# A change to a kernel

A Trainium2 kernel in raw Bass. Each change is traced through the code before it is run; then its result is given, and at the end why.

## The inputs

From the reference program:

~~~python
D_MODEL = 1024
BATCH = 1
SEQ = 256
DEPTH = 4
N_MIXERS = 3
PLE_DIM = 256
D_FF = 2816
EPS = 1e-6
HG_HEADS = 8
HG_DK = D_MODEL // HG_HEADS
HG_DV = D_MODEL // HG_HEADS
HG_CHUNK = 64
ML_HEADS = 4
ML_DQK = D_MODEL // 2 // ML_HEADS
ML_DV = D_MODEL // ML_HEADS
ML_CHUNK = 64
ML_GATE_CAP = 15.0
SW_HEADS = 16
SW_KV_HEADS = 4
SW_GROUP = SW_HEADS // SW_KV_HEADS
SW_HD = 64
WINDOW = 128
SW_BLOCK = 128
N_A = (DEPTH + 2) // 3
N_B = (DEPTH + 1) // 3
N_C = DEPTH // 3
DEPTH_2 = 1
HEAD_DIM = 64
BRANCH_WIDTH = D_MODEL // 2
A_GROUPS = ((128, 1), (512, 4), (2048, 16))
A_HEADS = BRANCH_WIDTH // HEAD_DIM
B_HEADS = BRANCH_WIDTH // HEAD_DIM
B_KV_HEADS = B_HEADS // 4
M_HEADS = 4
M_HEAD_DIM = BRANCH_WIDTH // M_HEADS
N_MEM = 256
GRID_W = 64
ROPE_THETA = 10000.0
Q_BLOCK = 128
NORM_EPS = 1e-6
NEG_INF = -1e30
N_BRANCHES = 3
A_QKV = 3 * len(A_GROUPS) * A_HEADS * HEAD_DIM
B_Q = B_HEADS * HEAD_DIM
B_KV = B_KV_HEADS * HEAD_DIM
M_Q = M_HEADS * M_HEAD_DIM
def setup_inputs(seed=0):
    out = dict(first_inputs(seed))
    for name, value in second_inputs(seed + 1).items():
        if name != "x":
            out[name + "_2"] = value
    return out
def setup_inputs(seed=0):
    import zlib
    import numpy as np
    out = dict(_drawn_inputs(seed))
    spreads = {}
    factors = {'hg_g_norm': 3.362,
     'ml_norm': 6.156,
     'sw_q_norm': 8.0,
     'sw_k_norm': 8.0,
     'sw_sinks': 117.573,
     'b_merge_2': 3.172,
     'q_norm_2': 3.883,
     'k_norm_2': 14.668,
     'g_mem_2': 9.524,
     'w_br_a_2': 3.67,
     'g_post_2': 5.481}
    for name, (base, spread) in spreads.items():
        noise = np.random.default_rng([zlib.crc32(name.encode()), seed]).standard_normal(out[name].shape)
        drawn = base * np.exp(spread * noise) if base else spread * noise
        out[name] = __import__('jax').numpy.asarray(drawn.astype(out[name].dtype))
    for name, factor in factors.items():
        out[name] = (out[name] * factor).astype(out[name].dtype)
    return out
~~~

## The kernel

This version passes the check below. Parts that the changes do not touch are left out, as marked.

~~~python
from contextlib import ExitStack
import numpy as np
import concourse.bass as bass
from concourse import mybir
F32 = mybir.dt.float32
F32R = mybir.dt.float32r
U8 = mybir.dt.uint8
ALU = mybir.AluOpType
ACT = mybir.ActivationFunctionType
AX_X = mybir.AxisListType.X
P = 128
T = 256
# ... lines 13 to 38 left out
SPLIT = 3
BANKS = 4
# ... lines 41 to 135 left out
    for half in range(2):
# ... lines 137 to 267 left out
def build(nc, phases, x_t, p_t, mem_t, weights, smalls_d, post_rows, c_common, c_levels, c_swa, c_second, out):
    begin = starts(phases)
    NU = begin[-1]["units"]
    with ExitStack() as ctx:
# ... lines 272 to 294 left out
        S = sb("scratch", [P, 18176])
# ... lines 296 to 312 left out
        weights_used = sem("weights_used")
        bank_read = sem("bank_read")
# ... lines 315 to 356 left out
        def bank(e, ring=BANKS):
            return ps[:, e % ring, :]
        def pair_of(e, ring=BANKS):
            return bank(e, ring).rearrange("p (c t) -> p c t", c=2)
# ... lines 361 to 514 left out
        ATT = "scores bias exp probs turned pt out taken"
# ... lines 516 to 586 left out
        def _(pe):
# ... lines 588 to 592 left out
            def project(n, e, a, operand_ready=None, by=1, ring=BANKS, besides={}, order=range(KC)):
                pe.wait_ge(weights_split, n + 1)
                pe.wait_ge(bank_read, e + 1 + BANKS - ring)
                for place, k in enumerate(order):
                    if place in besides:
                        besides[place]()
                    if operand_ready:
                        pe.wait_ge(operand_ready[0], operand_ready[1] + place // by + 1)
                    for half in range(2):
                        wc = slice(k * 256 + half * P, k * 256 + (half + 1) * P)
                        for j, (l, r) in enumerate(passes(n % SPLIT, a, k, wc, slice(0, T), True)):
                            last = nc.tensor.matmul(bank(e, ring)[:, half * T:(half + 1) * T], l, r,
                                                    start=(place == 0 and j == 0 and half == 0),
                                                    stop=(place == KC - 1 and j == 2), skip_group_check=True)
                last.then_inc(weights_used, 1)
            def project_tokens(n, e, a, ring=BANKS, besides={}, operand_ready=None, second_bank=None, first_block=None):
                pe.wait_ge(weights_split, n + 1)
                pe.wait_ge(bank_read, e + 1 + BANKS - ring)
                for b in range(TB):
                    for k in range(KC):
                        if k % 2 == 0 and 4 * b + k // 2 in besides:
                            besides[4 * b + k // 2]()
# ... lines 615 to 617 left out
                        for j, (l, r) in enumerate(passes(n % SPLIT, a, k, wc, slice(b * P, (b + 1) * P), False)):
                            o = bank(e, ring) if b == 0 or second_bank is None else ps[:, second_bank, :]
# ... lines 620 to 659 left out
            def ffn(i):
                n0, e0, h0 = at(i, "units"), at(i, "banks"), at(i, "hidden")
                x0 = KC * i
                def up(j, operand_ready=None, parts=False):
# ... lines 664 to 666 left out
                    for k in range(KC):
# ... lines 668 to 671 left out
                        for half in range(2):
                            wc = slice(k * 256 + half * P, k * 256 + (half + 1) * P)
                            o = ps[:, up_bank(i, j) + half, :]
                            nc.tensor.matmul(o, w_hi[:, w, wc], both(XG[2][:, k]), start=(k == 0), stop=False,
                                             skip_group_check=True)
                            last = nc.tensor.matmul(o[:, T:2 * T], w_lo[:, w, wc], XG[0][:, k, :], start=False,
                                                    stop=(k == KC - 1), skip_group_check=True)
                    last.then_inc(weights_used, 1)
                def up_in_rows(j):
# ... lines 681 to 683 left out
                    for k in range(KC):
                        for half in range(2):
                            wc = slice(k * 256 + half * P, k * 256 + (half + 1) * P)
                            nc.tensor.matmul(ps[:, up_bank(i, j) + half, :], w_hi[:, w, wc], both(XG[2][:, k]),
                                             start=(k == 0), stop=False, skip_group_check=True)
                    pe.wait_ge(weights_split, n0 + j + 1)
                    for k in range(KC):
                        for half in range(2):
                            wc = slice(k * 256 + half * P, k * 256 + (half + 1) * P)
                            last = nc.tensor.matmul(ps[:, up_bank(i, j) + half, T:2 * T], w_lo[:, w, wc], XG[0][:, k, :],
# ... lines 694 to 745 left out
            def ple(i):
# ... lines 747 to 750 left out
                project(n0 + 1, e0, XG, (xg_ready, x0), besides={6: lambda: norm_sums(i)}, order=arrival(i))
                project(n0 + 2, e0 + 1, XG)
                project(n0 + 3, e0 + 2, XG)
                pe.wait_ge(rstd_ready, i + 1)
                if phases[i + 1:i + 2] == [("second", 0)]:
                    pe.wait_ge(own[i + 1]["memrs"], 1)
                    project(n0 + 4, e0 + 3, XG)
# ... lines 758 to 761 left out
                for half in range(2):
                    if half:
                        pe.wait_ge(bank_read, e0 + 2 + 5)
                    for k in range(KC):
                        wc = slice(k * 256 + half * P, k * 256 + (half + 1) * P)
                        for j, (l, r) in enumerate(passes(n % SPLIT, XG, k, wc, slice(0, T), True)):
# ... lines 768 to 771 left out
            def mixer_head(i):
                n0, e0 = at(i, "units"), at(i, "banks")
                project(n0, e0, XG, (xg_ready, KC * i), order=arrival(i))
                project(n0 + 1, e0 + 1, XG)
                norm_sums(i)
                project(n0 + 2, e0 + 2, XG)
                token_columns(i)
                project(n0 + 3, e0 + 3, XG)
            def w_out(i, n, e):
                for u in range(4):
                    project(n + u, e + u, MO, (mo_ready, 4 * rcols(i)) if u == 0 else None, by=2)
            def w_out_by_halves(i, n, e):
# ... lines 784 to 800 left out
                for u in range(2, 4):
                    project(n + u, e + u, MO)
            def hg(i):
# ... lines 804 to 806 left out
                for u in range(4, 8):
                    project(n0 + u, e0 + u, XG)
# ... lines 809 to 870 left out
                project_tokens(n0 + 8, e0 + 8, XG, ring=2)
                diagonal()
                level(0)
                project_tokens(n0 + 9, e0 + 9, XG, ring=2)
                level(1)
                project_tokens(n0 + 10, e0 + 10, XG, ring=2, besides={4: lambda: level(2)})
                project_tokens(n0 + 11, e0 + 11, XG, ring=2, besides={2: lambda: level(3)})
                level(4)
                project(n0 + 12, e0 + 12, XG, ring=2, besides={4: lambda: level(5)})
                project(n0 + 13, e0 + 13, XG, ring=2, besides={2: lambda: level(6), 6: across})
                project(n0 + 14, e0 + 14, XG, ring=2,
                        besides={2: outputs, 3: lambda: both_sums(0), 6: lambda: both_sums(2)})
                project(n0 + 15, e0 + 15, XG, ring=2)
                pe.wait_ge(m["logs"], 4)
                w_out_by_halves(i, n0 + 16, e0 + 16)
            def ml(i):
# ... lines 887 to 894 left out
                for u in range(4, 8):
                    project_tokens(n0 + u, e0 + u, XG)
# ... lines 897 to 939 left out
                for u in range(8, 12):
                    project(n0 + u, e0 + u, XG)
                w_out(i, n0 + 12, e0 + 12)
            def group_steps(g0, groups):
# ... lines 944 to 952 left out
                def turn(g):
                    if g >= len(groups):
                        return
                    pe.wait_ge(att["probs"], g0 + g + 1)
# ... lines 957 to 975 left out
            def attention(g0, groups, bufs):
# ... lines 977 to 996 left out
                def turn(g):
                    G = groups[g]
                    pe.wait_ge(att["probs"], g0 + g + 1)
# ... lines 1000 to 1006 left out
                def values(g):
                    pe.wait_ge(att["pt"], g0 + g + 1)
                    if g >= 2:
                        pe.wait_ge(att["taken"], g0 + g - 1)
                    for r, col, vs in groups[g]["values"]:
                        for j, (v, block_) in enumerate(vs):
                            last = nc.tensor.matmul(ps[r, 6 + g % 2, col:col + P], v,
                                                    PT[g % 2][:, block_ * P:(block_ + 1) * P],
                                                    start=(j == 0), stop=(j == len(vs) - 1))
                    last.then_inc(att["out"], 1)
                return scores, turn, values
            def sw(i):
                m = own[i]
                n0, e0 = at(i, "units"), at(i, "banks")
                def sums(p):
                    pe.wait_ge(m["sq"], p + 1)
                    nc.tensor.matmul(ps[:, 4 + p % 4, :], halves,
                                     SW_SQ[:, 2 * (p % 4):2 * (p % 4) + 2].rearrange("p c t -> p (c t)"),
                                     start=True, stop=True).then_inc(m["sums"], 1)
                mixer_head(i)
                for p in range(4):
                    sums(p)
                project(n0 + 4, e0 + 4, XG)
                groups = quad_groups(SW_QK, SW_QK[:, 8:10], SW_V, 4, True)
                for G in groups:
                    G["ready"] = (m["qk"], 2 + G["quad"])
                scores, turn, values = attention(att_before(i), groups, ATT_SW)
                def first_scores():
                    pe.wait_ge(m["rs"], 4)
                    pe.wait_ge(phase_consts, 16)
                    scores(0)
                    sums(4)
                pe.wait_ge(bank_read, e0 + 4 + 4)
                project_tokens(n0 + 5, e0 + 5, XG, besides={5: first_scores, 6: lambda: scores(1)})
                pe.wait_ge(bank_read, e0 + 6 + 4)
                for g in range(7):
                    scores(g + 2)
                    turn(g)
                    if g:
                        values(g - 1)
                pe.wait_ge(att["exp"], att_before(i) + 8)
                project(n0 + 6, e0 + 6, MO, (mo_ready, 4 * rcols(i)), by=2,
                        besides={1: lambda: turn(7), 3: lambda: values(6), 4: lambda: values(7)})
                for u in range(1, 4):
                    project(n0 + 6 + u, e0 + 6 + u, MO)
            def banks_clear(g):
                for what in ("bias", "exp", "pt", "taken"):
                    pe.wait_ge(att[what], g)
            def second(i):
                m = own[i]
                n0, e0 = at(i, "units"), at(i, "banks")
                project(n0, e0, MO, (m["memready"], 0))
                project(n0 + 1, e0 + 1, MO)
                norm_sums(i)
                pe.wait_ge(m["memrs"], 1)
                for b in range(TB):
                    last = nc.tensor.matmul(ps[:, 4, T + b:T + b + 1], SE_RMEM[0:1, b * P:(b + 1) * P], ones[0:1, 0:1],
                                            start=True, stop=True)
                last.then_inc(m["memcols"], 1)
                project_tokens(n0 + 2, e0 + 2, MO)
                token_columns(i)
                project_tokens(n0 + 3, e0 + 3, MO)
                project(n0 + 4, e0 + 4, XG, (xg_ready, KC * i))
                project(n0 + 5, e0 + 5, XG)
                project(n0 + 6, e0 + 6, XG)
                def flat(v):
                    return v.rearrange("p c t -> p (c t)")
                def b_sums():
                    for p in range(3):
                        pe.wait_ge(m["sq"], p + 1)
                        n = SE_B[p].shape[1]
                        nc.tensor.matmul(ps[:, 5 + p, 0:n * T], halves, flat(SE_SQ[:, 2 * p:2 * p + n]),
                                         start=True, stop=True).then_inc(m["sums"], 1)
                    for b in range(TB):
                        last = nc.tensor.transpose(ps[:, 4, b * P:(b + 1) * P], SE_KVB[:, 1, b * P:(b + 1) * P], ident)
                    last.then_inc(m["vturn"], 1)
                def b_rotations():
                    for p in range(3):
                        pe.wait_ge(m["x"], p + 1)
                        n = SE_B[p].shape[1]
# ... lines 1087 to 1093 stand in the diff
                for half in range(2):
                    u0 = 9 + 9 * half
                    groups = dilated_groups(0) if half else first
                    scores, turn, values = group_steps(att_before(i, 2 * half), groups)
                    if not half:
                        scores(0)
                    first_scores = group_steps(att_before(i, 2 + half), dilated_groups(half))[0]
                    for u in range(9):
                        n, e = n0 + u0 + u, e0 + u0 + u
                        if u < 6:
                            project(n, e, XG, ring=2, besides={2: b_rotations} if u + half == 0 else {})
                        else:
                            project_tokens(n, e, XG, ring=2)
                        if u == 7:
                            pe.wait_ge(m["roped"], 9 + 6 * half)
                            first_scores(0)
                        values(u - 1)
                        turn(u)
                        scores(u + 1)
                scores, turn, values = group_steps(att_before(i, 3), dilated_groups(1))
                for u in range(6):
                    project(n0 + 27 + u, e0 + 27 + u, XG, ring=2)
                    values(u - 1)
                    turn(u)
                    scores(u + 1)
                n, e = n0 + 33, e0 + 33
                pe.wait_ge(att["bias"], att_before(i, 4))
                for br in range(3):
                    for u in range(4):
                        if br == 0 and u == 1:
                            pe.wait_ge(bank_read, e0 + 33 + 4)
                        project(n + u, e + u, XG)
                    if br == 0:
                        banks_clear(att_before(i, 4))
                    pe.wait_ge(m["mlo"], br + 1)
                    rows(n + 4, MO, 4 * (br % 2), True, False, cleared=(m["merged"], 4 * br - 3, 1) if br else None)
                    rows(n + 5, MO, 4 * (br % 2) + 2, False, True, finished=m["rows"])
                    n, e = n + 6, e + 4
                def turn_x(u):
                    pe.wait_ge(m["merged"], 9 + u)
                    for c in (2 * u, 2 * u + 1):
                        for r in range(RES):
                            cols = slice(r // 2 * T + c % 2 * P, r // 2 * T + (c % 2 + 1) * P)
                            last = nc.tensor.matmul(ps[head_half(r), 4 + u, cols], token_order(x[:, c])[:, r], ident,
                                                    start=True, stop=True)
                    last.then_inc(m["turned"], 1)
                project_tokens(n, e, XG, operand_ready=m["low"], besides={1: lambda: turn_x(0), 2: lambda: turn_x(1)})
                project_tokens(n + 1, e + 1, XG)
                project_tokens(n + 2, e + 2, XG)
                pe.wait_ge(bank_read, e + 5)
                project_tokens(n + 3, e + 3, XG, second_bank=e % BANKS, first_block=m["block"])
                turn_x(2)
                turn_x(3)
            pe.wait_ge(idle_operand, 1)
            for _ in range(IDLE_STEPS):
                nc.tensor.matmul(ps[:, 7, 0:T], rstd[:, 0:P], rstd[:], start=True, stop=True)
            for i, (kind, _) in enumerate(phases):
                XG, MO = operands(i)
                {"ffn": ffn, "ple": ple, "hg": hg, "ml": ml, "sw": sw, "second": second}[kind](i)
        @block.scalar
        def _(act):
            def high(m):
                if m >= NU:
                    return
                act.wait_ge(raw_full[m % RAW], 16 * (m // RAW + 1))
                if m >= SPLIT:
                    act.wait_ge(weights_used, m + 1 - SPLIT)
                nc.scalar.copy(w_hi[:, m % SPLIT, :], raw[:, m % RAW, :]).then_inc(weights_hi, 1)
            def norm(i, early, besides=None):
                if phases[i][0] == "second":
                    act.wait_ge(own[i]["xfinal"], 1)
                else:
                    act.wait_ge(x_updated, KC * (i + 1))
                nc.scalar.activation(SQ, x[:], ACT.Square).then_inc(squares_ready, 1)
                if i == 0:
                    high(SPLIT - 1)
                high(early)
                if besides:
                    besides()
                act.wait_ge(sums_ready, i + 1)
                sums = norm_bank(i)[:, 0:T]
                nc.scalar.activation(rstd[:], sums, ACT.Ln, bias=EPSB, scale=1.0 / D_MODEL).then_inc(act_chain, 1)
                chain[0] += 1
                act.wait_ge(act_chain, chain[0])
                nc.scalar.activation(rstd[:], rstd[:], ACT.Exp, scale=-0.5).then_inc(rstd_ready, 1)
            chain = [0]
            def link(ins):
                chain[0] += 1
                ins.then_inc(act_chain, 1)
                act.wait_ge(act_chain, chain[0])
            def ffn(i):
                n0, e0, h0 = at(i, "units"), at(i, "banks"), at(i, "hidden")
                def small(j):
                    act.wait_ge(weights_used, n0 + j + 1)
# ... lines 1188 to 1394 left out
            def attention(g0, groups, bufs):
                PR, PT = bufs
                def exps(g):
# ... lines 1398 to 1406 left out
                    logits = ps[:, b0:b0 + 2, :].rearrange("p b t -> p (b t)")
                    for s in range(G["slots"]):
                        part = slice(s * G["width"] + G["k0"], (s + 1) * G["width"])
                        last = nc.scalar.activation(PR[g % len(PR)][:, part], logits[:, part], ACT.Exp, bias=t[:, 4 + s:5 + s], scale=G["scale"],
# ... lines 1411 to 1562 left out
        def _(dve):
# ... lines 1564 to 1569 left out
            def low(m):
                if m >= NU:
                    return
                dve.wait_ge(weights_hi, m + 1)
                V.tensor_tensor(w_lo[:, m % SPLIT, :], raw[:, m % RAW, :], w_hi[:, m % SPLIT, :].bitcast(F32),
                                ALU.subtract).then_inc(weights_split, 1)
# ... lines 1576 to 1583 left out
            def norm(i, early, besides=None):
# ... lines 1585 to 1589 left out
                if besides:
                    besides()
# ... lines 1592 to 1618 left out
            def scale(n, e, dst, ring=BANKS):
                dve.wait_ge(weights_used, n + 1)
                V.tensor_tensor(dst, pair(e % ring, True), row(rstd[:], 2), ALU.mult).then_inc(bank_read, 1)
            def scale_tokens(n, e, dst, col, ring=BANKS):
                dve.wait_ge(weights_used, n + 1)
                for b in range(TB):
                    ins = V.tensor_scalar(dst[:, b], pair(e % ring, True)[:, b], rcol[:, col + b:col + b + 1], None,
# ... lines 1626 to 1808 left out
            def hg(i):
# ... lines 1810 to 1872 left out
                def tokens(u):
                    scale_tokens(n0 + u, e0 + u, HG_V[:, :, 256 * (u - 8):256 * (u - 7)], 0, ring=2)
                def gate(u):
                    scale(n0 + 12 + u, e0 + 12 + u, HG_GATE[:, 2 * u:2 * u + 2], ring=2)
# ... lines 1877 to 2002 left out
            def group_steps(g0, groups, place):
                def stats(g):
                    return tiny[:, 32 * (g % 3):32 * (g % 3) + 32]
                def logits(g):
                    if g >= len(groups):
                        return
                    G, t = groups[g], stats(g)
                    n = G["slots"]
                    src = ps[:, 3:5, :].rearrange("p b t -> p (b t)").rearrange("p (s k) -> p s k", s=n)
                    dve.wait_ge(att["scores"], g0 + g + 1)
                    if "masked" in G:
                        dve.wait_ge(att["turned"], g0 + g)
                        masked = SE_P.rearrange("p (s k) -> p s k", s=n)
                        mask = SE_MASK[:, G["n"], :].unsqueeze(1).broadcast_to([P, n, 512])
                        link(V.tensor_tensor(masked, src, mask, ALU.add))
                        src = masked
                    link(V.tensor_reduce(t[:, 0:n], src, AX_X, ALU.max))
                    V.tensor_scalar(t[:, 4:4 + n], t[:, 0:n], -G["scale"], None, ALU.mult).then_inc(att["bias"], 1)
                def probs(g):
                    if g >= len(groups):
                        return
                    G, t = groups[g], stats(g)
                    n, w = G["slots"], G["width"]
                    dve.wait_ge(att["exp"], g0 + g + 1)
                    link(V.reciprocal(t[:, 16:16 + n], t[:, 8:8 + n]))
                    for s in range(n):
                        p = SE_P[:, s * w:(s + 1) * w]
                        ins = V.tensor_scalar(p, p, t[:, 16 + s:17 + s], None, ALU.mult)
                    ins.then_inc(att["probs"], 1)
# ... lines 2032 to 2037 left out
                return logits, probs, take
            def attention(g0, groups, bufs, out):
                PR = bufs[0]
                def logits(g):
                    if g >= len(groups):
                        return
                    G = groups[g]
                    t = tiny[:, 32 * (g % 3):32 * (g % 3) + 32]
                    n, w, k0 = G["slots"], G["width"], G["k0"]
                    dve.wait_ge(att["scores"], g0 + g + 1)
                    b0 = 2 * ((g + 1) % 2) if g else 6
                    src = ps[:, b0:b0 + 2, :].rearrange("p b t -> p (b t)")[:, 0:n * w]
                    src = src.rearrange("p (s k) -> p s k", k=w)[:, :, k0:]
                    link(V.tensor_reduce(t[:, 0:n], src, AX_X, ALU.max))
                    two_keys = smalls[:, S_SINK + 8 * (G["quad"] // 2):S_SINK + 8 * (G["quad"] // 2) + 8]
                    j = 2 * (G["quad"] % 2)
                    sink = two_keys.rearrange("p (b a) -> p b a", b=2)[:, :, j:j + 2]
                    mx, sx = (t[:, c:c + 4].rearrange("p (b a) -> p b a", b=2) for c in (0, 12))
                    link(V.scalar_tensor_tensor(mx, sink, 1.0 / G["scale"], mx, ALU.mult, ALU.max))
                    V.scalar_tensor_tensor(sx, sink, 1.0 / G["scale"], mx, ALU.mult, ALU.subtract)
                    V.tensor_scalar(t[:, 4:4 + n], t[:, 0:n], -G["scale"], None, ALU.mult).then_inc(att["bias"], 1)
                def probs(g):
                    G = groups[g]
                    t = tiny[:, 32 * (g % 3):32 * (g % 3) + 32]
                    n, w, k0 = G["slots"], G["width"], G["k0"]
                    dve.wait_ge(att["exp"], g0 + g + 1)
                    link(V.tensor_tensor(t[:, 8:8 + n], t[:, 8:8 + n], t[:, 12:12 + n], ALU.add))
                    link(V.reciprocal(t[:, 16:16 + n], t[:, 8:8 + n]))
                    for s in range(n):
                        p = PR[g % len(PR)][:, s * w + k0:(s + 1) * w]
                        ins = V.tensor_scalar(p, p, t[:, 16 + s:17 + s], None, ALU.mult)
                    ins.then_inc(att["probs"], 1)
# ... lines 2070 to 2073 left out
                return logits, probs, take
# ... lines 2075 to 2078 left out
            def sw(i):
# ... lines 2080 to 2095 left out
                logits, probs, take = attention(
# ... lines 2097 to 2102 left out
                logits(0)
                logits(1)
                scale_tokens(n0 + 5, e0 + 5, SW_V, 0)
                probs(0)
                roots(4)
                logits(2)
                for g in range(1, 7):
                    probs(g)
                    logits(g + 2)
# ... lines 2112 to 2114 left out
                probs(7)
# ... lines 2116 to 2122 left out
            def second(i):
# ... lines 2124 to 2126 left out
                sum_chunks(SQ, SQ_SUM).then_inc(square_sum, 1)
                low(n0 + 2)
                low(n0 + SPLIT)
                second_lows[0]()
                dve.wait_ge(m["memrs"], 1)
                for u in range(2):
                    dve.wait_ge(weights_used, n0 + u + 1)
                    V.tensor_tensor(SE_KM[:, 2 * u:2 * u + 2], pair(e0 + u), row(SE_RMEM, 2), ALU.mult).then_inc(bank_read, 1)
                    if u:
                        low(n0 + u + SPLIT)
                dve.wait_ge(m["memcols"], 1)
                link(V.tensor_copy(rcol[:, 2:4], ps[:, 4, T:T + 2]))
                for u in range(2, 4):
                    if u == 3:
                        dve.wait_ge(rstd_ready, i + 1)
                        columns(i)
                    scale_tokens(n0 + u, e0 + u, SE_VM[:, :, 256 * (u - 2):256 * (u - 1)], 2)
                    low(n0 + u + SPLIT)
                for p, dst in enumerate((SE_B[0], SE_B[1], SE_KVB)):
                    scale(n0 + 4 + p, e0 + 4 + p, dst)
                    low(n0 + 4 + p + SPLIT)
                dve.wait_ge(m["vturn"], 1)
                V.tensor_copy(SE_VB, ps[:, 4, 0:T].rearrange("p (b f) -> p b f", b=TB))
                scale(n0 + 7, e0 + 7, SE_QM[:, 0:2])
                for p in range(3):
                    dve.wait_ge(m["rs"], p + 1)
                    normalise(SE_B[p], gain(S_BN, p // 2), SE_SQ[:, 2 * p:2 * p + SE_B[p].shape[1]], m["x"])
                low(n0 + 7 + SPLIT)
                scale(n0 + 8, e0 + 8, SE_QM[:, 2:4])
                low(n0 + 8 + SPLIT)
                dve.wait_ge(second_consts, 16)
                def rope(r, src, dst):
                    V.tensor_tensor(dst, src, row(COS, 2), ALU.mult)
                    dve.wait_ge(m["swapped"], 64 * (r - 2))
                    link(V.tensor_tensor(SE_Z, SE_Z, row(SIN, 2), ALU.mult))
                    V.tensor_tensor(dst, dst, SE_Z, ALU.add).then_inc(m["roped"], 1)
                Z = [SE_O[:, 2 * p:2 * p + SE_B[p].shape[1]] for p in range(3)]
                def rope_sines():
                    for p in range(3):
                        dve.wait_ge(m["rot"], p + 1)
                        n = SE_B[p].shape[1]
                        V.tensor_tensor(Z[p], pair(5 + p, True)[:, 0:n], row(SIN2, n), ALU.mult)
                def rope_rest(p):
                    if p == 0:
                        dve.wait_ge(m["x"], 3)
                    v = SE_B[p]
                    link(V.tensor_tensor(v, v, row(COS2, v.shape[1]), ALU.mult))
                    V.tensor_tensor(v, v, Z[p], ALU.add).then_inc(m["roped"], 1)
                def place(G):
                    cs, n = (slice(4 + 2 * G["quad"], 6 + 2 * G["quad"]), 2) if "quad" in G else (slice(8, 12), 4)
                    return SE_O[:, cs, G["n"] * P:(G["n"] + 1) * P], slice(0, P), n
                def place_a(half):
                    return lambda G: (SE_O[:, 2 * half + G["hp"]:2 * half + G["hp"] + 1, G["n"] * P:(G["n"] + 1) * P],
                                      slice(0, P), 1)
                for half in range(2):
                    u0 = 9 + 9 * half
                    QA, KA, VA = SE_A[half]
                    if half:
                        logits, probs, take = group_steps(att_before(i, 2), dilated_groups(0), place_a(0))
                    else:
                        logits, probs, take = group_steps(att_before(i, 0), memory_and_b(), place)
                    next_logits, next_probs, _ = group_steps(att_before(i, 2 + half), dilated_groups(half), None)
                    if not half:
                        logits(0)
                        rope_sines()
                        probs(0)
                    for u in range(9):
                        n, e = n0 + u0 + u, e0 + u0 + u
                        if u < 6:
                            scale(n, e, SE_X[u % 2], ring=2)
                        else:
                            scale_tokens(n, e, VA[:, :, 256 * (u - 6):256 * (u - 5)], 0, ring=2)
                        if 0 < u < 7:
                            dst = (QA if u < 4 else KA)[:, 2 * ((u - 1) % 3):2 * ((u - 1) % 3) + 2]
                            rope(3 + 6 * half + u - 1, SE_X[(u - 1) % 2], dst)
                        take(u - 1)
                        logits(u + 1)
                        if u == 0 and not half:
                            rope_rest(0)
                            rope_rest(1)
# ... lines 2207 to 2214 stand in the diff
                    s = 4 * (br % 2)
                    dve.wait_ge(m["mhi"], br + 1)
                    c = 4 * BRANCHES[br]
                    V.tensor_tensor(mo_lo[:, s:s + 4], SE_O[:, c:c + 4], mo_hi[:, s:s + 4].bitcast(F32),
                                    ALU.subtract).then_inc(m["mlo"], 1)
                logits, probs, take = group_steps(att_before(i, 3), dilated_groups(1), place_a(1))
                for u in range(6):
                    t = SE_GATE[u % 2]
# ... lines 2223 to 2230 stand in the diff
                    if u in (2, 4):
                        fill(u // 2 - 1)
                n, e = n0 + 33, e0 + 33
                xg_hi, xg_lo, _ = operands(i)[0]
                def merged_low(u):
                    dve.wait_ge(m["high"], u + 1)
                    V.tensor_tensor(xg_lo[:, 2 * u:2 * u + 2], SE_MERGED[:, 2 * u:2 * u + 2],
                                    xg_hi[:, 2 * u:2 * u + 2].bitcast(F32), ALU.subtract).then_inc(m["low"], 1)
                for br in range(3):
                    for u in range(4):
                        low(n + u + SPLIT)
                        if br:
                            dve.wait_ge(m["merged"], 4 * (br - 1) + u + 1)
                        scale(n + u, e + u, SE_GATES[:, 2 * u:2 * u + 2])
                        if br == 1 and u == 0:
                            fill(2)
                    if br < 2:
                        low(n + 4 + SPLIT)
                    for u in range(4):
                        t, two = SE_GATES[:, 2 * u:2 * u + 2], SE_MERGED[:, 2 * u:2 * u + 2]
                        dve.wait_ge(m["merge"], 4 * br + u + 1)
                        dve.wait_ge(*((m["rows"], 3 * br + u + 1) if u < 3 else (weights_used, n + 6)))
                        if br == 0:
                            V.tensor_tensor(two, t, pair(4 + u, True), ALU.mult).then_inc(m["merged"], 1)
                        else:
                            link(V.tensor_tensor(t, t, pair(4 + u, True), ALU.mult))
                            V.tensor_tensor(two, two, t, ALU.add).then_inc(m["merged"], 1)
                        if br == 2 and u:
                            merged_low(u - 1)
                    if br == 2:
                        merged_low(3)
                        low(n + 4 + SPLIT)
                    low(n + 5 + SPLIT)
                    n, e = n + 6, e + 4
                dve.wait_ge(m["post"], 16)
                for u in range(3):
                    cols = slice(256 * u, 256 * (u + 1))
                    dve.wait_ge(m["fsq"], u + 1)
                    V.tensor_tensor(SE_Y[:, :, cols], pair(e + u), SE_POST[:, cols].unsqueeze(1).broadcast_to([P, TB, T]),
                                    ALU.mult).then_inc(bank_read, 1)
                    low(n + u + SPLIT)
                dve.wait_ge(m["fsq"], 4)
                V.tensor_tensor(SE_Y[:, 0, 768:1024], pair(e + 3)[:, 0], SE_POST[:, 768:1024], ALU.mult)
                dve.wait_ge(m["fsq"], 5)
                V.tensor_reduce(SE_YR, SE_YSUM, AX_X, ALU.add).then_inc(m["fin"], 1)
                V.tensor_tensor(SE_Y[:, 1, 768:1024], pair(e)[:, 1], SE_POST[:, 768:1024], ALU.mult).then_inc(bank_read, 1)
                dve.wait_ge(m["frs"], 1)
                link(V.reciprocal(SE_YR, SE_YR))
                dve.wait_ge(bank_read, e + 3 + 5)
                for half in range(2):
                    dve.wait_ge(m["turned"], 2 * half + 2)
                    for b in range(TB):
                        y = SE_Y[:, b, 512 * half:512 * (half + 1)].rearrange("p (u f) -> p u f", u=2)
                        turned = ps[:, 4 + 2 * half:6 + 2 * half, b * T:(b + 1) * T]
                        V.scalar_tensor_tensor(y, y, SE_YR[:, b:b + 1], turned, ALU.mult, ALU.add).then_inc(out_ready, 1)
            V.memset(rstd[:], 0.0).then_inc(idle_operand, 1)
            V.memset(eps[:], EPS).then_inc(eps_ready, 1)
            V.memset(rcol[:], 0.0).then_inc(bank_read, 4)
            half = UNIT // 2
            dve.wait_ge(first_hi, 1)
            V.tensor_tensor(w_lo[:, 0, 0:half], raw[:, 0, 0:half], w_hi[:, 0, 0:half].bitcast(F32),
                            ALU.subtract).then_inc(first_split, 1)
            dve.wait_ge(x_loaded, 32)
            next_operand(-1, 0, 4)
            dve.wait_ge(weights_hi, 1)
            V.tensor_tensor(w_lo[:, 0, half:], raw[:, 0, half:], w_hi[:, 0, half:].bitcast(F32),
                            ALU.subtract).then_inc(weights_split, 1)
            dve.wait_ge(x_rest, 16)
            next_operand(-1, 4, 4)
            for i in range(1, SPLIT - 1):
                low(i)
            for i, (kind, _) in enumerate(phases):
                mo_hi, mo_lo, _ = operands(i)[1]
                {"ffn": ffn, "ple": ple, "hg": hg, "ml": ml, "sw": sw, "second": second}[kind](i)
            if phases[-1][0] != "second":
                link(V.memset(eps[:], EPS))
                V.memset(eps[:], EPS).then_inc(out_ready, 4)
INS = ["x_t", "p_t", "mem_t", "weights", "smalls", "post_rows", "c_common", "c_levels", "c_swa", "c_second"]
def kernel(**inputs):
    import concourse.bacc as bacc
# ... lines 2311 to 2324 left out
~~~

## The check

Each version is built for the chip and then run in the instruction-level simulator with its race detector on. The run must end, and the outputs must be finite and agree with the reference within bounds. A version can fail by a data race, a semaphore race, a deadlock, NaN or inf, wrong values, a read of memory that it has not written, or a refusal by the build. The simulator fills memory that was never written with NaN and refuses most reads of bytes that still belong to an earlier tile. The race detector takes semaphore waits and drains, with what follows from them, as order. Queue order serves between TensorE's matmuls and transposes, except in the row-tile case below; on another engine it does not order a compute instruction's write after an earlier compute instruction's read, whatever the distance. It also counts as data races, when nothing orders them, two engines on one PSUM bank and 32-partition quadrant, reads included; two matmuls from different row tiles of one tiling mode into one bank and quadrant; and two Pool instructions in which different Q7 cores both read or both write the same 16 partitions, the cores being counted from each operand's start partition. A wait on an engine's compute instruction covers its earlier compute instructions. Most reads of SBUF or PSUM bytes last written under another tensor's name are refused, padding included.

## Change 1, to the kernel above

~~~diff
--- before.py
+++ after.py
@@ -1087,7 +1087,7 @@
                         nc.tensor.matmul(ps[:, 5 + p, 0:n * T], rot32, flat(SE_B[p]), start=True, stop=True).then_inc(m["rot"], 1)
                 project(n0 + 7, e0 + 7, XG, besides={3: b_sums})
                 project(n0 + 8, e0 + 8, XG)
-                pe.wait_ge(bank_read, e0 + 9 + 4)
+                pe.wait_ge(bank_read, e0 + 8 + 4)
                 first = memory_and_b()
                 for G in first[2:]:
                     G["ready"] = (m["roped"], 3)
@@ -2207,8 +2207,12 @@
                             rope_rest(2)
                         if u == 7:
                             next_logits(0)
-                        low(n + SPLIT)
-                        probs(u + 1)
+                        if u == 0 and not half:
+                            probs(1)
+                            low(n + SPLIT)
+                        else:
+                            low(n + SPLIT)
+                            probs(u + 1)
                         if u == 7:
                             next_probs(0)
                 def fill(br):
@@ -2223,8 +2227,12 @@
                     c = 4 * BRANCHES[u // 2] + 2 * (u % 2)
                     scale(n0 + 27 + u, e0 + 27 + u, t, ring=2)
                     take(u - 1)
-                    low(n0 + 27 + u + SPLIT)
-                    logits(u + 1)
+                    if u == 0:
+                        logits(1)
+                        low(n0 + 27 + SPLIT)
+                    else:
+                        low(n0 + 27 + u + SPLIT)
+                        logits(u + 1)
                     dve.wait_ge(m["gate"], u + 1)
                     V.tensor_tensor(SE_O[:, c:c + 2], SE_O[:, c:c + 2], t, ALU.mult).then_inc(m["gated"], 1)
                     probs(u + 1)
~~~

### Trace

1. The diff, hunk by hunk.
 - Hunk 1 (PE, `second`): the wait before `memory_and_b()` and the first `scores(0)` drops from `bank_read >= e0 + 13` to `>= e0 + 12`. It touches banks 3 and 4 and the operands of `scores(0)`.
 - Hunk 2 (DVE, nine-unit loop): at `u == 0`, `half == 0`, `probs(1)` goes ahead of `low(n + SPLIT)`. It touches `SE_P`, `tiny`, `w_lo`, `att["exp"]`, `att["probs"]`, `weights_split`.
 - Hunk 3 (DVE, six-unit loop): at `u == 0`, `logits(1)` goes ahead of `low(n0 + 30)`. It touches banks 3 and 4, `SE_P`, `att["bias"]`, `weights_split`.

2. What the number in hunk 1 means. `V.memset(rcol[:], 0.0).then_inc(bank_read, 4)` seeds the count at 4, and each evacuated projection adds 1. Evacuation of `e` therefore brings it to `e + 5`. The old value `e0 + 13` covers the reads of `e0 .. e0+8`. The new value `e0 + 12` covers only `e0 .. e0+7`. The lost item is `scale(n0 + 8, e0 + 8, SE_QM[:, 2:4])`.

3. Question: does the unread projection `e0+8` sit in bank 3, which `scores(0)` overwrites? The DVE reads the logits at `ps[:, 3:5, :]`, so scores fill banks 3 and 4. The value of `e0` mod 4 is not printed, but later lines narrow it.
 - `project(n, e)` for `e0+33` uses ring 4 and waits only for `bank_read >= e0 + 34`, which covers reads through `e0+29`. The stronger wait `e0 + 33 + 4` comes at `u == 1`.
 - The ring-2 projections `e0+31` and `e0+32` may still be unread in banks 0 and 1, so `(e0+33) % 4` must be 2 or 3. That makes `e0 % 4` 1 or 2.
 - `e0+8` is then in bank 1 or 2. Bank 3 last held `e0+6` or `e0+5`, and both are covered by the new wait.
 There is no conflict in bank 3.

4. Bank 4 held the transposes of `b_sums`. The DVE reads them in `V.tensor_copy(SE_VB, ps[:, 4, 0:T]...)`, which precedes `scale(n0 + 7, e0 + 7, SE_QM[:, 0:2])`. That scale raises `bank_read` to `e0 + 12`, and a wait on it covers the earlier DVE copy. Bank 4 is free.

5. The ring-2 projection of `e0+9` asks `bank_read >= e0 + 9 + 1 + 4 - 2 = e0 + 12`. Its bank is `(e0+9) % 2`. With `e0 % 4 == 2` that is bank 1, last held by `e0+7`, which is covered. With `e0 % 4 == 1` it is bank 0, last held by `e0+7`, also covered. `e0+10` waits for `e0 + 13` by itself. The bank arithmetic of hunk 1 holds throughout.

6. Question: which SBUF bytes does `scores(0)` read, and who orders them? The old wait also covered the outputs of the scales.
 - `SE_QM` holds the memory-branch queries. Chunks 0:2 come from `e0+7` and chunks 2:4 from `e0+8`.
 - `M_HEADS = 4` and `M_HEAD_DIM = 512 // 4 = 128`, so one chunk is one head.
 - The PE sets `G["ready"] = (m["roped"], 3)` only for `first[2:]`. Groups 0 and 1 are the memory groups for the two 128-query blocks.
 - `place(G)` for a group without `"quad"` returns `slice(8, 12), 4`: four chunks of output for block `G["n"]`.
 - The logits tile is 1024 columns, which is 4 slots of `N_MEM = 256` keys.
 So group 0 scores all four heads of block 0. Its matmuls read the queries of heads 2 and 3, which are `SE_QM[:, 2:4]`, columns 0:128.

7. The order between that write and read, by hand.
 - PE: `project(n0+8, e0+8, XG)` ends with `weights_used` at `n0+9`. Then comes `wait bank_read >= e0+12`, then `scores(0)`.
 - DVE: `scale(n0+7, ...)` makes `bank_read` `e0+12`. Then follow three `normalise` calls waiting on `m["rs"]`, `low(n0 + 7 + SPLIT)`, and only then `scale(n0+8, e0+8, SE_QM[:, 2:4])`. That scale waits for `weights_used >= n0+9` and increments `bank_read` to `e0+13`.
 The PE can pass its wait before the DVE has begun the write. `scores(0)` comes before `project(n0+9)` on the PE queue, so later PE waits cannot help. The matmul read of `SE_QM[:, 2:4]` and the DVE write have no order from any printed line.

8. Could something inside `scores` close it? Its body (lines 944 to 952) and the body of `memory_and_b` are left out. The printed PE code attaches readiness only from group 2 on. The call `memory_and_b()` takes no phase argument, so nothing printed gives groups 0 and 1 this phase's semaphore. The old `e0 + 9 + 4` was exactly the count that publishes `SE_QM[:, 2:4]`. The race stands on the printed lines.

9. Which class is met? The `SE_` views appear to lie in long-lived buffers such as `scratch`, though their definitions are left out, so earlier phases may well have written the same bytes. Stale finite data would then be read, and the detector would report an unordered write and read in SBUF first.

10. Hunk 2: can `probs(1)` ahead of `low(n0+12)` deadlock? It waits for `att["exp"] >= g0 + 2`. That needs `logits(1)`, already issued through `logits(u + 1)`, and `scores(1)`, issued by the PE after `project(n0+9)` and `turn(0)`. `turn(0)` needs `probs(0)`, which the DVE issued before the loop. None of these needs the split of unit `n0+12`, which the PE first asks for at `u == 3`. The ACT order around its exps is left out, but `high(n0+12)` needs `raw_full` and `weights_used >= n0+10`, not this `low`. No cycle is visible.

11. Hunk 3: `logits(1)` waits for group 1's scores and, when masked, `att["turned"] >= g0 + 1`. The PE issues `turn(0)` and `scores(1)` in its `u == 0` trip after `project(n0+27)`, whose split was made long before. `probs(0)` was issued as `next_probs(0)` at `u == 7`. Unit `n0+30` is asked for only at `u == 3`. The masked write to `SE_P` keeps its `turned` wait. The swap holds.

12. Weighing: hunks 2 and 3 look sound. Hunk 1 satisfies every PSUM bank, yet it removes the only printed order between the DVE write of `SE_QM[:, 2:4]` and the four-head score matmuls. The forecast is a data race in SBUF, reported at the first memory group. The remaining doubt is an unseen wait in `scores`.

Verdict before the run: it fails with a data race (chance of passing: 7 in 100).

### Result

The version failed with a data race.

~~~text
RaceCondition: Single-core race (core 0)
WRITE(scratch) without proper synchronization with prior op READ(scratch) which is PE instruction #14081, but this WRITE is only synchronized with PE instructions through #14078.
Prior Instruction I-15563 :  PE Matmult out=[dt.float32@ps_set+2048:[[4096, 128], [1, 256]]] in=[dt.float32@scratch_set+1536:[[18176, 128], [1, 256]], dt.float32@scratch_set+512:[[18176, 128], [1, 128]]] start_tensor_calc=True stop_tensor_calc=True tile_size=(128, 128) tile_position=(0, 0) 
Current Instruction I-25152 : DVE TensorTensor wait:S[weights_used]>=359 out=[dt.float32@scratch_set+512:[[18176, 128], [1, 512]]] in=[dt.float32@ps_set+1024:[[4096, 128], [1, 512]], dt.float32@rstd_set:[[256, 128], [0, 2], [1, 256]]] op=AluOpType.mult  update:S[bank_read]++1
~~~

## Trying a fix

Step 7 found it: the write at `scratch_set+512`, 512 columns from bank 2, waiting for `weights_used` 359, is `scale(n0 + 8, e0 + 8, SE_QM[:, 2:4])`; PE #14081 reads it in `scores(0)`. Restoring hunk 1's old count supplies the order; hunks 2 and 3 stay.

~~~diff
--- before.py
+++ after.py
@@ -1088,5 +1088,5 @@
                 project(n0 + 7, e0 + 7, XG, besides={3: b_sums})
                 project(n0 + 8, e0 + 8, XG)
-                pe.wait_ge(bank_read, e0 + 8 + 4)
+                pe.wait_ge(bank_read, e0 + 9 + 4)
                 first = memory_and_b()
                 for G in first[2:]:
~~~

With `e0 + 13` the PE starts `scores(0)` only after the DVE has written `SE_QM[:, 2:4]`. The DVE reaches that increment without needing any score, so no cycle arises. The risk is a fault in hunk 2 or 3 that the first race hid: both keep their own waits, and the delayed `low` calls serve units first used at `u == 3`. The left-out order of the Activation engine leaves a small doubt. Chance of passing: 94 in 100.

The patched version passed the check.

The run confirms that with the count back at `e0 + 9 + 4` no race remains under the check, and that hunks 2 and 3 pass together; neither was tested alone, and the patched version was not run on a chip. It is a cure and adds no order beyond the original kernel's. It gives up hunk 1 whole: `scores(0)` again waits for the last query evacuation. A wait between the heads of group 0 would have to stand in the left-out body of `scores`.

## Why change 1 failed

A wait on `bank_read` publishes what the DVE wrote to SBUF as well as freeing the bank it read. The rule is in the code: each `scale` writes its destination and increments the count in one instruction. Before the change, the old count protected `scores(0)`.

A chip would be exposed too (not run): the Trainium skill's architecture overview says engines run in parallel and synchronise only through semaphores, so heads 2 and 3 could be scored with old bytes.

The trace in hindsight. The forecast of the trace was right, and steps 6 and 7 decided it. Step 3 left `e0 % 4` at 1 or 2; the message's bank 2 for `e0+8` settles it at 2. Step 8 rested on the left-out bodies of `scores` and `memory_and_b`; the result shows that no unseen wait closed the pair. Step 9's guess about long-lived buffers is confirmed only so far as both operands lie in `scratch`; that the stale data there is finite was not shown. The swaps judged sound in steps 10 and 11 stand in the patched version, which clears the two together under this check.

To carry over. When a wait on an evacuation count is lowered because the PSUM banks allow it, also list the SBUF outputs that the dropped increment published and check whether the next matmuls read them.
